# A change to a kernel

A Trainium2 kernel in raw Bass. Each change is traced through the code before it is run; then its result is given, and at the end why.

## The inputs

From the reference program:

~~~python
D_MODEL = 1024
BATCH = 1
SEQ = 256
DEPTH = 2
HEAD_DIM = 64
ROPE_THETA = 10000.0
Q_BLOCK = 128
LN_EPS = 1e-5
A_HEADS = 4
A_KV_RANK = 128
A_IDX_HEADS = 4
A_IDX_DIM = 64
A_TOPK_MAX = 256
B_HEADS = 4
B_BLOCK = 256
B_TOPK_BLOCKS = 3
C_HEADS = 8
C_KV_HEADS = 2
C_WINDOW = 128
N_BRANCH = 3
A_W = A_HEADS * HEAD_DIM
B_W = B_HEADS * HEAD_DIM
C_W = C_HEADS * HEAD_DIM
MIX_W = A_W + B_W + C_W
IN_SIZES = (A_W, A_KV_RANK, A_IDX_HEADS * A_IDX_DIM, A_IDX_DIM, A_IDX_HEADS,
            B_W, B_W, B_W,
            C_W, C_KV_HEADS * HEAD_DIM, C_KV_HEADS * HEAD_DIM,
            N_BRANCH * D_MODEL)
N_IN = sum(IN_SIZES)
N_EXPERTS = 16
N_GROUPS = 4
EXPERTS_PER_GROUP = N_EXPERTS // N_GROUPS
TOP_K = 2
D_EXPERT = 512
DN_ALPHA = (2 * DEPTH) ** 0.25
DN_BETA = (8 * DEPTH) ** -0.25
CHUNK = 64
N_BRANCHES = 3
BRANCH_WIDTH = 512
SB_HEADS = 8
SB_HEAD_DIM = BRANCH_WIDTH // SB_HEADS
CONV_CHANNELS = BRANCH_WIDTH
CONV_WIDTH = 31
GLA_HEADS = 4
GLA_GATE_RANK = 16
def setup_inputs(seed=0):
    out = dict(first_inputs(seed))
    for name, value in second_inputs(seed + 1).items():
        if name != "x":
            out[name + "_2"] = value
    return out
def setup_inputs(seed=0):
    import zlib
    import numpy as np
    out = dict(_drawn_inputs(seed))
    spreads = {}
    factors = {'c_sinks': 4.986, 'conv_ln_b_2': 4.765, 'gla_b_alpha_2': 8.0}
    for name, (base, spread) in spreads.items():
        noise = np.random.default_rng([zlib.crc32(name.encode()), seed]).standard_normal(out[name].shape)
        drawn = base * np.exp(spread * noise) if base else spread * noise
        out[name] = __import__('jax').numpy.asarray(drawn.astype(out[name].dtype))
    for name, factor in factors.items():
        out[name] = (out[name] * factor).astype(out[name].dtype)
    return out
~~~

## The kernel

This version passes the check below. Parts that the changes do not touch are left out, as marked.

~~~python
from contextlib import ExitStack
import concourse.bass as bass
from concourse import mybir
F32 = mybir.dt.float32
F32R = mybir.dt.float32r
I32 = mybir.dt.int32
ALU = mybir.AluOpType
ACT = mybir.ActivationFunctionType
AX = mybir.AxisListType
P = 128
DM = 1024
TT = 2
DEPTH = 2
DH = 64
# ... lines 15 to 21 left out
RING = 3
UNIT = 2048
HALF = UNIT // 2
AHEAD = 5
# ... lines 26 to 40 left out
FB = DFF // 256
# ... lines 42 to 56 left out
    def value(self, scale=1, more=0):
        v = self.const * scale + more
        for reg, step in self.terms:
            v = reg * (step * scale) + v
        return v
# ... lines 62 to 64 left out
    def slot(self, n):
        return self.const % n
# ... lines 67 to 99 left out
    for i, (grp, tt) in enumerate(groups):
        here = dict(grp=grp, tt=tt, n=i)
        last = i == len(groups) - 1
# ... lines 103 to 121 left out
PLAN1, T_AFTER_MIX1 = plan_mixer1()
# ... lines 123 to 143 left out
    t, g, s, steps, fills, done = 4, 2, 0, [], {("proj", 0): 0}, 0
# ... lines 145 to 257 left out
    earlier = np.where(k < q, 0.0, NEG)
# ... lines 259 to 263 left out
    parts = {
        "ident": np.eye(P),
        "mask_causal": np.concatenate([zero, causal], axis=1),
        "mask_window": np.concatenate([band, causal], axis=1),
        "mask_earlier": np.concatenate([zero, earlier], axis=1),
        "rope": np.concatenate([rope[0], rope[1]], axis=1),
# ... lines 270 to 282 left out
def build(nc, d, const_at, stacks=2):
    d_const, out = d["shape_constants"], d["out_0_dram"]
    n_const = d_const.shape[1]
    with ExitStack() as ctx:
        def sb(name, shape, dt=F32, scope=ctx):
            return scope.enter_context(nc.sbuf_tensor(name, shape, dt))
        def sem(name):
            return ctx.enter_context(nc.semaphore(name))
        g_bank = [ctx.enter_context(nc.psum_tensor(f"g_bank{i}", [P, 512], F32)) for i in range(4)]
# ... lines 292 to 295 left out
        w_hi = sb("w_hi", [P, RING, UNIT], F32R)
        w_lo = sb("w_lo", [P, RING, UNIT], F32R)
# ... lines 298 to 300 left out
        gains = sb("gains", [P, 2, DM])
# ... lines 302 to 306 left out
        mean_sq = sb("mean_sq", [P, TT, 2])
# ... lines 308 to 372 left out
        ffn_y = sb("ffn_y", [P, TT, DM], scope=ffn)
        ffn_junk = sb("ffn_junk", [P, DM], scope=ffn)
        ffn_silu = sb("ffn_silu", [P, TT, 256], scope=ffn)
        ffn_hid = sb("ffn_hid", [P, TT, 256], scope=ffn)
        ffn_t_hi = sb("ffn_t_hi", [P, 2, 2, TT * P], F32R, scope=ffn)
        ffn_t_lo = sb("ffn_t_lo", [P, 2, 2, TT * P], F32R, scope=ffn)
        w_end_hi = sb("w_end_hi", [P, UNIT], F32R, scope=ffn)
        w_end_lo = sb("w_end_lo", [P, UNIT], F32R, scope=ffn)
# ... lines 381 to 399 left out
        mix_y = gate2[:, :, 2 * DM:3 * DM]
        mix_junk = proj[:, 1, 3 * DM:4 * DM]
# ... lines 402 to 429 left out
        hi_ready, lo_ready, w_used = sem("hi_ready"), sem("lo_ready"), sem("w_used")
        g_free = [sem(f"g_free{i}") for i in range(4)]
# ... lines 432 to 439 left out
        gate_ready, merged_ready, var_ready, rstd_ready, out_ready, row_out = (
            sem(n) for n in ("gate_ready", "merged_ready", "var_ready", "rstd_ready", "out_ready", "row_out"))
# ... lines 442 to 463 left out
        tile_up_ready, tile_silu_ready, tile_hid_ready, tile_t_ready = (
            sem(n) for n in ("tile_up_ready", "tile_silu_ready", "tile_hid_ready", "tile_t_ready"))
# ... lines 466 to 470 left out
        def unit_is_used(eng, u):
            eng.wait_ge(w_used, u.value(2, 2 * RING + 2))
        def half_is_split(u, h):
            nc.tensor.wait_ge(lo_ready, u.value(2, 2 * RING + 1 + h))
        def split_hi(u, h, skipped=0):
            place = u + h // 2
            nc.scalar.wait_ge(w_used, u.value(2, 1 + h - 2 * RING * skipped))
            nc.scalar.wait_ge(landed[half_slot(u, h)], place.turn(RING).value(32, 32))
            nc.scalar.activation(half_of(w_hi, u, h), half_of(w_raw, u, h), ACT.Copy).then_inc(hi_ready, 1)
        def split_lo(u, h):
            nc.vector.wait_ge(hi_ready, u.value(2, 1 + h))
            nc.vector.tensor_tensor(half_of(w_lo, u, h), half_of(w_raw, u, h), half_of(w_hi, u, h).bitcast(F32),
                                    ALU.subtract).then_inc(lo_ready, 1)
        ASIDE, END = (w_aside_hi, w_aside_lo), (w_end_hi, w_end_lo)
# ... lines 485 to 494 left out
            def ahead(u, k=0):
                split(u, 2 * k + AHEAD)
                split(u, 2 * k + AHEAD + 1)
            return ahead
        def mm3(dst, a_hi, a_lo, b_hi, b_lo, first, last):
            nc.tensor.matmul(dst, a_hi, b_hi, start=first, stop=False)
            nc.tensor.matmul(dst, a_hi, b_lo, start=False, stop=False)
            return nc.tensor.matmul(dst, a_lo, b_hi, start=False, stop=last)
        def g_wait(f):
            nc.tensor.wait_ge(g_free[f.slot(4)], f.turn(4).value(1, 1))
            return g_bank[f.slot(4)]
# ... lines 506 to 552 left out
        def norm_first(src, dst, tt, gain, gains_at, times=1):
# ... lines 554 to 561 left out
            for kq in range(2):
                cols = slice(kq * 512, (kq + 1) * 512)
# ... lines 564 to 566 left out
        def norm_second(dst, tt, norm, bias, halves=range(2)):
# ... lines 568 to 570 left out
            for kq in halves:
                cols = slice(kq * 512, (kq + 1) * 512)
# ... lines 573 to 596 left out
        def ffn_fills(f):
            return [[f + (4 + 2 * tt + nb) for nb in range(2)] for tt in range(TT)]
        s_tiles = [s_bank[:, tt * 512:(tt + 1) * 512] for tt in range(TT)]
        def first_tiles(f):
# ... lines 601 to 606 stand in the diff
            at = layer1(l, rho)
            return dict(u=at["u"] + U_LAYER, g=at["g"] + G_LAYER, t=at["t"] + T_LAYER, s=at["s"] + S_LAYER)
        def group_steps(part):
            if part == "start":
# ... lines 611 to 650 left out
        def _(sp):
            sp.dma_start(const[:, 0:P], d_const[:, 0:P]).then_inc(const_in, 16)
            sp.dma_start(x[:, 0, :], d["x"][:, 0:P, :].rearrange("a p n -> p (a n)")).then_inc(x_in, 16)
            def load(u, src, n=512, k=4):
                s = u.slot(RING)
                dst = w_raw[:, s, :].rearrange("p (k n) -> p k n", k=k)[:, :, 0:n]
# ... lines 657 to 718 left out
                    def down(u, w, j):
                        src = d[f"{w}_w_down_2"][bass.ds(l, 1), bass.ds(j * 256, 256), :]
                        load(u, src.rearrange("a (k p) n -> p (a k) n", p=P), DM, 2)
# ... lines 722 to 832 left out
        def _(act):
# ... lines 834 to 878 left out
            for l in range(DEPTH):
# ... lines 880 to 926 left out
                for st in PLAN1:
# ... lines 928 to 932 left out
                    elif kind == "gate":
# ... lines 934 to 936 left out
                        if half and h:
                            unit_is_used(act, u + k)
                            for tt in range(TT):
                                b = (f + (12 + 2 * n + tt)).slot(4)
                                act.activation(gate[:, tt, n * 512:(n + 1) * 512], g_bank[b][:, :], ACT.Tanh, scale=0.5).then_inc(g_free[b], 1)
# ... lines 942 to 950 left out
                    elif kind == "exp":
# ... lines 952 to 955 left out
                        for h in range(4):
                            act.activation(pr[:, h, :], sc[:, h, :], ACT.Exp, bias=neg_max[:, i % 2, h:h + 1],
                                           accum_out=row_sum[:, i % 2, h:h + 1])
# ... lines 959 to 968 left out
                for k in range(4):
                    ahead(u + 22, k)
                    if k == 2:
# ... lines 972 to 989 stand in the diff
                    rnd = done + r
# ... lines 991 to 1002 left out
            for l in range(DEPTH):
                first, mixer, second = layer2(l, done)
                def in_root(i, n, junk):
                    act.wait_ge(x_ready, 3 * l + (2 * DEPTH + 1 + i))
                    for tt in range(TT):
                        act.activation(junk, x[:, tt, :], ACT.Square, scale=DM ** -0.5, accum_out=mean_sq[:, tt, 0:1])
                        act.drain()
                    act.sem_inc(square_ready, 1)
                    act.wait_ge(var_ready, At(8 + n, (l, 11)).value(1, 1))
                    act.activation(rstd_in[:, :], rstd_in[:, :], ACT.Sqrt)
# ... lines 1013 to 1023 stand in the diff
                def feed_forward(at, i, n, w, t_next):
                    u, f, t = at["u"], at["g"], at["t"]
                    in_root(i, n, ffn_junk[:, :])
                    def silu_tile(tt, bank):
                        act.activation(ffn_silu[:, tt, :], bank[:, 0:256], ACT.Silu, scale=rstd_in[:, tt:tt + 1])
# ... lines 1029 to 1058 left out
                    d9, d10, end = u + (U_FFN - 2), u + (U_FFN - 1), u + U_FFN
                    t10, fills = t + (2 + 2 * FB), ffn_fills(f)
# ... lines 1061 to 1068 left out
                    for h in range(2):
                        split_hi_to(END, d10, h)
# ... lines 1071 to 1073 left out
                    act.drain().then_inc(tile_silu_ready, 1)
                    hid_tile(t10, 0, 1)
# ... lines 1076 to 1083 stand in the diff
                    silu_tile(1, s_tiles[1])
                    act.drain().then_inc(up_silu_ready, 1)
                    hid_tile(t10 + 1, 1, 1)
                    split_hi(end, 2)
                    act.activation(root_of[:, :], c("ones", 0, 1), ACT.Sqrt)
# ... lines 1089 to 1096 stand in the diff
                    split_hi(end, 4)
                feed_forward(first, 0, 0, 0, mixer["t"])
                u, f, t = mixer["u"], mixer["g"], mixer["t"]
                in_root(1, 3, mix_junk)
                def proj_out(i, fill):
                    blk = PROJ2_ORDER[i]
                    unit_is_used(act, u + UNITS2.index(("proj", i, 1)))
                    for tt in range(TT):
                        b = (f + (fill + tt)).slot(4)
                        act.activation(proj[:, tt, blk * 512:(blk + 1) * 512], g_bank[b][:, :],
                                       {4: ACT.Sigmoid, 7: ACT.Silu}.get(blk, ACT.Copy),
                                       scale=rstd_in[:, tt:tt + 1]).then_inc(g_free[b], 1)
# ... lines 1109 to 1118 left out
                for st in PLAN2:
# ... lines 1120 to 1124 left out
                    elif kind == "lr_out":
                        unit_is_used(act, u + UNITS2.index(("lr", 0, 0)))
                        b = (f + st["fill"]).slot(4)
                        act.activation(lr_t[:, :], g_bank[b][0:16, 0:TT * P], ACT.Copy).then_inc(g_free[b], 1)
                        act.drain().then_inc(lr_t_ready, 1)
                        act.sem_inc(g_free[(f + (st["fill"] + 1)).slot(4)], 1)
# ... lines 1131 to 1152 left out
                    elif kind == "gate_out":
# ... lines 1154 to 1157 left out
                        for tt in range(TT):
                            b = (f + (st["fill"] + tt)).slot(4)
                            act.activation(gate2[:, tt, n * 512:(n + 1) * 512], g_bank[b][:, :], ACT.Tanh,
                                           scale=rstd_half[:, tt:tt + 1]).then_inc(g_free[b], 1)
# ... lines 1162 to 1200 left out
                    elif kind == "gla_q":
                        tf = t + st["t"]
                        act.wait_ge(t_ready, tf.value(1, 1))
                        for v in range(2):
                            act.activation(lin_qt[:, v, :, :], t_bank[tf.slot(2)][:, :].rearrange("p (h n) -> p h n", h=2), ACT.Copy,
                                           scale=c("chunk_of", v, v + 1))
# ... lines 1207 to 1222 left out
                    elif kind == "gla_out":
# ... lines 1224 to 1233 left out
                        for tt in range(TT):
                            for h in range(4):
                                act.activation(gla_o[:, tt, h * P:(h + 1) * P], gla_o[:, tt, h * P:(h + 1) * P], ACT.Copy,
                                               scale=mean_sq8[:, tt, h:h + 1])
# ... lines 1238 to 1247 left out
                split_hi(u + 37, 0)
                ahead(u + 35)
                act_xt(t + (T_AFTER_MIX2 + 4), 2, MERGED[1])
                end, fills = u + 39, mix_fills(f)
                split_hi(u + 38, 1)
# ... lines 1253 to 1266 stand in the diff
                feed_forward(second, 2, 8, 1, None if l == DEPTH - 1 else layer2(l + 1, done)[0]["t"])
        @block.tensor
        def _(pe):
            pe.sem_inc(w_used, 2 * RING)
# ... lines 1271 to 1282 left out
            def idle_products(bank, n):
                for _ in range(n):
                    pe.transpose(bank[:, 0:P], ident, ident)
            def x_quads(t, rows_before, tt, idle=0):
                for kq in range(2):
                    if kq == 0:
                        idle_products(t_wait(t + 2 * tt), idle)
                    pe.wait_ge(row_ready, rows_before + (2 * tt + kq + 1))
                    bank = t_wait(t + (2 * tt + kq))
                    for j in range(4):
                        last = pe.transpose(bank[:, j * P:(j + 1) * P], x[:, tt, (4 * kq + j) * P:(4 * kq + j + 1) * P], ident)
                    last.then_inc(t_ready, 1)
            for l in range(DEPTH):
# ... lines 1296 to 1298 left out
                if l == 0:
                    idle_products(t_wait(t), 10)
# ... lines 1301 to 1304 left out
                for tt in range(TT):
                    bank = g_wait(f + tt)
                    if tt == 0:
                        idle_products(bank, 8 if l else 24)
                    for half in range(2):
                        uu = u + half
# ... lines 1311 to 1421 left out
                def merged_quads(blk):
                    pe.wait_ge(merged_ready, 2 * l + (blk + 1))
                    for tt in range(TT):
                        bank = t_wait(t + (T_AFTER_MIX1 + 2 * blk + tt))
# ... lines 1426 to 1428 left out
                def out_unit(half, blk, tts):
                    uu = u + (26 + 2 * half + blk)
                    s = uu.slot(RING)
                    for h in range(2):
                        half_is_split(uu, h)
                        for tt in tts:
                            ff = f + (36 + 2 * blk + tt)
                            bank = g_bank[ff.slot(4)] if half or h else g_wait(ff)
                            for k in (2 * h, 2 * h + 1):
                                kk = 4 * half + k
                                last = mm3(bank[:, :], xt_hi[:, kk, tt * P:(tt + 1) * P], xt_lo[:, kk, tt * P:(tt + 1) * P],
                                           w_hi[:, s, k * 512:(k + 1) * 512], w_lo[:, s, k * 512:(k + 1) * 512], kk == 0, kk == 7)
                        if TT - 1 in tts:
                            last.then_inc(w_used, 1)
                    return last
                for blk in range(2):
                    for half in range(2):
                        uu = u + (22 + 2 * blk + half)
                        s = uu.slot(RING)
                        for h in range(2):
                            half_is_split(uu, h)
                            br, first, stop = ((h, True, True), (2, h == 0, h == 1))[half]
                            for tt in range(TT):
                                ff = f + (24 + 6 * blk + 2 * br + tt)
                                bank = g_wait(ff) if first else g_bank[ff.slot(4)]
                                for k in (2 * h, 2 * h + 1):
                                    kk = 8 * half + k
                                    last = mm3(bank[:, :], xt_hi[:, kk, tt * P:(tt + 1) * P], xt_lo[:, kk, tt * P:(tt + 1) * P],
                                               w_hi[:, s, k * 512:(k + 1) * 512], w_lo[:, s, k * 512:(k + 1) * 512],
                                               first and k == 2 * h, stop and k == 2 * h + 1)
                            last.then_inc(w_used, 1)
                        if blk == 1 and half == 0:
                            merged_quads(0)
# ... lines 1462 to 1481 stand in the diff
                    part = slice(tt * P, (tt + 1) * P)
                    for k in range(8):
                        last = mm3(s_bank[0:NE, part], wr_hi[:, k, :], wr_lo[:, k, :], xt_hi[:, k, part], xt_lo[:, k, part], k == 0, k == 7)
                last.then_inc(s_ready, 1)
                pe.wait_ge(router_t_ready, l + 1)
                bank = t_wait(t + (T_AFTER_MIX1 + 8))
# ... lines 1488 to 1491 left out
                idle_products(g_wait(spare), 16)
                pe.wait_ge(in_grp_ready, l + 1)
                bank = t_wait(t + (T_AFTER_MIX1 + 9))
# ... lines 1495 to 1497 left out
                idle_products(g_wait(spare), 18)
                R = rounds_loop(pe, 1, l + 1)
                with pe.Fori(0, R) as r:
                    at_r = in_round(l, done + r)
                    rnd = done + r
                    def run(part, g):
                        count = plus(At(0, (rnd, 16)), 0, g, 4)
                        for what, e, half, place in walk(part, at_r, g):
                            if what == "gather":
                                src = g if part == "start" else g + 1
                                pe.wait_ge(first_onehot_ready if part == "start" else onehot_ready, done + l + (r + 1))
# ... lines 1509 to 1541 left out
                            else:
# ... lines 1543 to 1549 left out
                                for h in range(2):
                                    half_is_split(place, h)
                                    if what == "down":
                                        for nb in range(2):
                                            kk, c0 = 2 * half + h, h * DM + nb * 512
# ... lines 1555 to 1566 left out
                    for groups in (range(NG - 1), (NG - 1,)):
                        pe.wait_ge(y_ready, 4 * rnd + (groups[-1] + 1))
                        for i in range(4):
                            tt, nb = i // 2, i % 2
# ... lines 1571 to 1581 left out
            for l in range(DEPTH):
# ... lines 1583 to 1590 left out
                def first_units(u, src, t, i, n_xt, bank_of):
                    if l == 0 and i == 0:
                        idle_products(t_wait(t), 64)
                    if l + i == 0:
                        xt_quads(src, t, i, 0)
                    for tt in range(TT):
                        bank = bank_of(tt)
                        for half in range(2):
                            uu = u + half
                            s = uu.slot(RING)
                            pe.wait_ge(xt_ready, XT_ALL2 * l + (2 * 10 + n_xt + 2 * tt + half + 1))
                            for h in range(2):
# ... lines 1603 to 1607 left out
                                if tt == TT - 1:
                                    last.then_inc(w_used, 1)
                                elif half == 1 and h == 0:
                                    xt_quads(src, t, i, 1)
                def feed_forward(at, i, w, n_xt, nxt):
                    u, f, t, s0 = at["u"], at["g"], at["t"], at["s"]
                    q0 = At(w * FB, (l, 2 * FB))
                    def gate_up(uj, sj, halves=(0, 1), tts=range(TT), homes=(None, None)):
                        if halves[0] == 0 and tts[0] == 0:
                            s_wait(sj)
                        for half in halves:
                            uu = uj + half
                            s = uu.slot(RING)
                            hi, lo = (a[:, :] for a in homes[half]) if homes[half] else (w_hi[:, s, :], w_lo[:, s, :])
                            for h in range(2):
                                half_is_split(uu, h)
                                for tt in tts:
                                    for k in (2 * h, 2 * h + 1):
                                        kk = 4 * half + k
                                        last = mm3(s_bank[:, tt * 512:(tt + 1) * 512], xt_hi[:, kk, tt * P:(tt + 1) * P],
                                                   xt_lo[:, kk, tt * P:(tt + 1) * P], hi[:, k * 512:(k + 1) * 512],
                                                   lo[:, k * 512:(k + 1) * 512], kk == 0, kk == 7)
                                if tts[-1] == TT - 1:
                                    last.then_inc(w_used, 1)
# ... lines 1632 to 1655 stand in the diff
                        else:
                            pe.wait_ge(tile_hid_ready, 2 * l + (w + 1))
# ... lines 1658 to 1662 left out
                    first_units(u, ffn_y, t, i, n_xt, lambda tt: g_wait(f + tt)[:, :])
# ... lines 1664 to 1673 left out
                    d9, d10, q9, q10 = u + (U_FFN - 2), u + (U_FFN - 1), q0 + (FB - 2), q0 + (FB - 1)
                    for tt in range(TT):
# ... lines 1676 to 1678 left out
                        down(d9, q9, False, False, ((tt, 0),))
                        hid_t(t + (2 + 2 * FB), q10, (tt,))
# ... lines 1681 to 1689 stand in the diff
                    return qk_t[64 * half:64 * half + 64, blk, a:a + n]
                def branch_quads(j, tj):
# ... lines 1692 to 1697 left out
                first_units(u, mix_y, t, 1, 4, lambda tt: g_wait(f + tt)[:, :])
                for st in PLAN2:
# ... lines 1700 to 1702 left out
                    elif kind == "unit":
                        uu = u + st["k"]
                        s = uu.slot(RING)
                        for h in range(2):
                            half_is_split(uu, h)
                            bank = g_bank[(f + st["fill"]).slot(4)] if h else g_wait(f + st["fill"])
# ... lines 1709 to 1711 left out
                            last.then_inc(w_used, 1)
# ... lines 1713 to 1829 left out
                for blk in range(2):
                    for j, br in enumerate(BRANCH2_ORDER):
                        uu = u + (29 + 3 * blk + j)
                        s = uu.slot(RING)
                        pe.wait_ge(xt_ready, XT_ALL2 * l + (2 * 10 + 9 + j))
                        for h in range(2):
                            half_is_split(uu, h)
                            for tt in range(TT):
                                ff = f + (32 + 6 * blk + 2 * j + tt)
                                bank = g_bank[ff.slot(4)] if h else g_wait(ff)
# ... lines 1840 to 1843 left out
                            last.then_inc(w_used, 1)
# ... lines 1845 to 1849 left out
                def out_unit(half, blk, tts):
                    uu = u + (35 + 2 * half + blk)
                    s = uu.slot(RING)
                    hi, lo = (a[:, :] for a in ASIDE) if (half, blk) == (0, 1) else (w_hi[:, s, :], w_lo[:, s, :])
                    for h in range(2):
                        half_is_split(uu, h)
                        for tt in tts:
                            ff = f + (44 + 2 * blk + tt)
                            bank = g_bank[ff.slot(4)] if half or h else g_wait(ff)
                            for k in (2 * h, 2 * h + 1):
                                kk = 4 * half + k
                                last = mm3(bank[:, :], xt_hi[:, kk, tt * P:(tt + 1) * P], xt_lo[:, kk, tt * P:(tt + 1) * P],
                                           hi[:, k * 512:(k + 1) * 512], lo[:, k * 512:(k + 1) * 512], kk == 0, kk == 7)
                        if TT - 1 in tts:
                            last.then_inc(w_used, 1)
                    return last
                pe.wait_ge(xt_ready, XT_ALL2 * l + (2 * 10 + 12))
                out_unit(0, 0, (0, 1))
# ... lines 1868 to 1874 stand in the diff
                xt_quads(ffn_y, second["t"], 2, 0)
                out_unit(1, 1, (1,))
                feed_forward(second, 2, 1, 13, None if l == DEPTH - 1 else (ffn_y, layer2(l + 1, done)[0]["t"], 0, 0, l + 1))
        @block.vector
        def _(dve):
# ... lines 1880 to 1889 left out
            def rope(src, lo, heads):
                dst = rot[:, :, lo:lo + heads * DH].rearrange("p t (h d) -> p t h d", d=DH)
# ... lines 1892 to 1916 left out
            def norm_in(dst, layer, i, tt, kq, gain=gains[:, 0, :]):
# ... lines 1918 to 1920 left out
                cols = slice(kq * 512, (kq + 1) * 512)
                dve.tensor_tensor(dst[:, tt, cols], x[:, tt, cols], gain[:, cols], ALU.mult).then_inc(normed_ready, 1)
            rho = dve.alloc_register("rounds_done_dve")
            dve.reg_mov(rho, 0)
            for l in range(DEPTH):
# ... lines 1926 to 2045 left out
                for blk in range(2):
                    for half in range(2):
# ... lines 2048 to 2050 left out
                        for br in ((0, 1) if half == 0 else (2,)):
                            for tt in range(TT):
# ... lines 2053 to 2056 left out
                                dve.scalar_tensor_tensor(out=m_ if br == 0 else gated[:, tt, :], in0=g_, scalar=1.0, in1=g_bank[b][:, :],
                                                         op0=ALU.add, op1=ALU.mult).then_inc(g_free[b], 1)
# ... lines 2059 to 2061 left out
                        if blk == 1 and half == 0:
                            dve_xt(t + T_AFTER_MIX1, At(8, (l, 16)), 2, MERGED[0])
# ... lines 2064 to 2071 stand in the diff
                            dve.wait_ge(wo_ready, 2 * l + (blk + 1))
                        else:
                            unit_is_used(dve, u + (28 + blk))
                        b = (f + (36 + 2 * blk + tt)).slot(4)
                        xs = x[:, tt, blk * 512:(blk + 1) * 512]
                        dve.scalar_tensor_tensor(out=xs, in0=xs, scalar=2 * ALPHA, in1=g_bank[b][:, :], op0=ALU.mult,
                                                 op1=ALU.add).then_inc(g_free[b], 1)
                        row_stats(x, tt, blk)
                        if tt and blk == 0:
# ... lines 2081 to 2089 stand in the diff
                aff_t = t_bank[tf.slot(2)][:, 0:TT * NE].rearrange("p (a b) -> p a b", a=TT)
                dve.tensor_tensor(sel[:, :, :], aff_t, b_router[:, :].unsqueeze(1).to_broadcast([P, TT, NE]), ALU.add)
# ... lines 2092 to 2121 left out
                def make_onehot():
# ... lines 2123 to 2126 left out
                        if g == 0:
                            dve.drain().then_inc(first_onehot_ready, 1)
# ... lines 2129 to 2135 stand in the diff
                    dve.tensor_scalar(grp_score[:, :, :], in_grp[:, :, :], 1.0, -NEG, ALU.subtract, ALU.mult)
                    dve.drain()
# ... lines 2138 to 2154 left out
                with dve.Fori(0, R) as r:
                    at_r = in_round(l, done + r)
                    rnd = done + r
                    def run(part, g):
                        count, held = plus(At(0, (rnd, 16)), 0, g, 4), []
                        for what, e, half, place in walk(part, at_r, g):
                            if last_down(part, what, e):
                                held.append(place)
                            elif half is not None:
                                ahead(place)
                                if what == "up" and half == 1:
# ... lines 2166 to 2168 left out
                                    dve.scalar_tensor_tensor(out=hid[:, e % 2, :], in0=g_bank[b][:, :],
                                                             scalar=comb_slot[:, bass.ds(g * EPG + e, 1)], in1=silu_g[:, e % 2, :],
                                                             op0=ALU.mult, op1=ALU.mult).then_inc(g_free[b], 1)
# ... lines 2172 to 2200 left out
                    for i in range(4):
                        tt, nb = i // 2, i % 2
# ... lines 2203 to 2205 left out
                        dve.tensor_tensor(a_, a_, g_bank[b][:, :], ALU.add).then_inc(g_free[b], 1)
# ... lines 2207 to 2231 left out
            for l in range(DEPTH):
                first, mixer, second = layer2(l, done)
                def in_root(n, sq):
                    dve.wait_ge(square_ready, 15 * l + (sq + 1))
                    dve.tensor_scalar(rstd_in[:, :], mean_sq[:, :, 0:1].rearrange("p a b -> p (a b)"), RMS_EPS, None, ALU.add)
                    dve.drain()
# ... lines 2238 to 2256 stand in the diff
                        cols = slice(nb * 512, (nb + 1) * 512)
                        dve.scalar_tensor_tensor(out=x[:, tt, cols], in0=dst[:, tt, cols], scalar=rstd[:, tt:tt + 1], in1=x[:, tt, cols],
                                                 op0=ALU.mult, op1=ALU.add)
                        if nxt is None:
                            dve.drain().then_inc(row_out, 1)
                        else:
                            dst_next, layer, i_next, t_next, n_xt = nxt
                            norm_in(dst_next, layer, i_next, tt, nb)
                    if tt == TT - 1:
                        dve.drain().then_inc(x_ready, 1)
# ... lines 2267 to 2269 left out
                def feed_forward(at, n, sq, i, w, nxt):
# ... lines 2271 to 2276 left out
                    def hid_tile(tf, q, tt, b):
                        dve.wait_ge(ffn_hi_ready, q.value(2, tt + 1))
                        part = slice(tt * P, (tt + 1) * P)
                        dve.tensor_tensor(ffn_t_lo[:, b, :, part], t_bank[tf.slot(2)][:, 0:256].rearrange("p (a b) -> p a b", a=2),
                                          ffn_t_hi[:, b, :, part].bitcast(F32), ALU.subtract).then_inc(t_free[tf.slot(2)], 1)
# ... lines 2282 to 2288 left out
                    def hid_t(tj, q):
                        for tt in range(TT):
                            hid_tile(tj + tt, q, tt, 0)
                        dve.drain().then_inc(ffn_t_ready, 1)
# ... lines 2293 to 2295 left out
                    for fill in range(4):
                        dve.sem_inc(g_free[(f + fill).slot(4)], 1)
# ... lines 2298 to 2310 left out
                    d9, d10, end = u + (U_FFN - 2), u + (U_FFN - 1), u + U_FFN
                    t10, q10, fills = t + (2 + 2 * FB), q0 + (FB - 1), ffn_fills(f)
# ... lines 2313 to 2325 left out
                    hid_tile(t10, q10, 0, 1)
                    dve.drain().then_inc(tile_t_ready, 1)
# ... lines 2328 to 2334 stand in the diff
                    dve.sem_inc(s_free, 1)
                    hid_tile(t10 + 1, q10, 1, 1)
                    dve.drain().then_inc(ffn_t_ready, 1)
                    split_lo(end, 2)
# ... lines 2339 to 2345 stand in the diff
                feed_forward(first, 0, 0, 0, 0, (mix_y, l, 1, mixer["t"], 4))
# ... lines 2347 to 2486 left out
                for pad in (30, 31):
                    dve.sem_inc(g_free[(f + pad).slot(4)], 1)
                for blk in range(2):
                    for j, br in enumerate(BRANCH2_ORDER):
# ... lines 2491 to 2501 left out
                        for tt in range(TT):
# ... lines 2503 to 2507 left out
                            dve.scalar_tensor_tensor(out=m_ if j == 0 else tmp, in0=g_, scalar=1.0, in1=g_bank[b][:, :],
                                                     op0=ALU.add, op1=ALU.mult).then_inc(g_free[b], 1)
# ... lines 2510 to 2517 left out
                end, fills, nxt = u + 39, mix_fills(f), (ffn_y, l, 2, second["t"], 20)
                split_lo(u + 38, 1)
# ... lines 2520 to 2530 stand in the diff
def kernel(**inputs):
# ... lines 2532 to 2546 left out
~~~

## The check

Each version is built for the chip and then run in the instruction-level simulator with its race detector on. The run must end, and the outputs must be finite and agree with the reference within bounds. A version can fail by a data race, a semaphore race, a deadlock, NaN or inf, wrong values, a read of memory that it has not written, or a refusal by the build. The simulator fills memory that was never written with NaN and refuses most reads of bytes that still belong to an earlier tile.

## Change 1, to the kernel above

~~~diff
--- before.py
+++ after.py
@@ -601,6 +601,8 @@
             return [g_bank[(f + tt).slot(4)] for tt in range(TT)]
         def mix_fills(f):
             return [[f + (44 + 2 * nb + tt) for nb in range(2)] for tt in range(TT)]
+        def out_at(l, i):
+            return 8 * l + (0, 3, 5)[i]
         def fence(eng):
             eng.sem_inc(fences[eng.engine], 1)
         def in_round(l, rho):
@@ -972,18 +974,20 @@
                         act_xt(t + T_AFTER_MIX1, 2, MERGED[0])
                 ahead(u + 26)
                 act_xt(t + (T_AFTER_MIX1 + 2), 2, MERGED[1])
-                ahead(u + 27)
-                split_hi(u + 28, AHEAD)
+                split_hi(u + 29, 1)
                 for tt in range(TT):
                     tile_root(tt, At(tt, (l, 4)))
+                    if tt == 0:
+                        split_hi(u + 30, 0)
                     act_xt(t + (T_AFTER_MIX1 + 4 + 2 * tt), 2, TILE[tt])
                 act.preload_act_table_set("sigmoid_and_others")
-                for h in range(2, 4):
+                for h in range(1, 3):
                     split_hi(u + 30, h)
                 act.wait_ge(s_ready, (at["s"] + (S_LAYER - 1)).value(1, 1))
                 act.activation(router_t[:, :], s_bank[0:NE, 0:TT * P], ACT.Sigmoid).then_inc(s_free, 1)
                 act.drain().then_inc(router_t_ready, 1)
-                split_hi(u + 30, 4)
+                for h in range(3, 5):
+                    split_hi(u + 30, h)
                 R = rounds_loop(act, 1, l + 1)
                 with act.Fori(0, R) as r:
                     at_r = in_round(l, done + r)
@@ -1013,11 +1017,10 @@
                     act.drain().then_inc(rstd_ready, 1)
                     act.activation(rstd_half[:, :], rstd_in[:, :], ACT.Copy, scale=0.5)
                     act.drain()
-                def squares(tt, fills, junk, factor):
-                    for nb in range(2):
-                        act.activation(junk[:, nb * 512:(nb + 1) * 512], g_bank[fills[tt][nb].slot(4)][:, :], ACT.Square,
-                                       scale=DM ** -0.5 / factor, accum_out=mean_sq[:, tt, nb:nb + 1])
-                        act.drain().then_inc(square_ready, 1)
+                def square(tt, nb, fills, junk, factor):
+                    act.activation(junk[:, nb * 512:(nb + 1) * 512], g_bank[fills[tt][nb].slot(4)][:, :], ACT.Square,
+                                   scale=DM ** -0.5 / factor, accum_out=mean_sq[:, tt, nb:nb + 1])
+                    act.drain().then_inc(square_ready, 1)
                 def root(tt, n):
                     act.wait_ge(var_ready, At(8 + n + tt, (l, 11)).value(1, 1))
                     act.activation(rstd[:, tt:tt + 1], rstd[:, tt:tt + 1], ACT.Sqrt).then_inc(rstd_ready, 1)
@@ -1076,8 +1079,9 @@
                     split_hi(end, 0, 1)
                     act.activation(root_of[:, :], c("ones", 0, 1), ACT.Sqrt)
                     split_hi(end, 1, 1)
-                    act.wait_ge(out_ready, 3 * l + (i + 1))
-                    squares(0, fills, ffn_junk[:, :], 0.5)
+                    for nb in range(2):
+                        act.wait_ge(out_ready, out_at(l, i) + nb + 1)
+                        square(0, nb, fills, ffn_junk[:, :], 0.5)
                     root(0, n + 1)
                     act.preload_act_table_set("silu_and_others")
                     unit_is_used(act, u + (U_FFN - 3))
@@ -1089,8 +1093,10 @@
                     if t_next is not None:
                         act_xt(t_next, 2, [(0, 0), (0, 1)])
                     split_hi(end, 3)
+                    act.wait_ge(out_ready, out_at(l, i) + 3)
+                    square(1, 0, fills, ffn_junk[:, :], 0.5)
                     unit_is_used(act, d10)
-                    squares(1, fills, ffn_junk[:, :], 0.5)
+                    square(1, 1, fills, ffn_junk[:, :], 0.5)
                     root(1, n + 1)
                     if t_next is not None:
                         act_xt(t_next + 2, 2, [(1, 0), (1, 1)])
@@ -1253,14 +1259,16 @@
                 for h in range(2):
                     split_hi(end, h, 1)
                 act.activation(root_of[:, :], c("ones", 0, 1), ACT.Sqrt)
-                act.wait_ge(out_ready, 3 * l + 2)
-                squares(0, fills, mix_junk, 1.0)
+                for nb in range(2):
+                    act.wait_ge(out_ready, out_at(l, 1) + nb + 1)
+                    square(0, nb, fills, mix_junk, 1.0)
                 root(0, 6)
                 split_hi(end, 2)
                 act_xt(second["t"], 2, [(0, 0), (0, 1)])
                 split_hi(end, 3)
-                unit_is_used(act, u + 38)
-                squares(1, fills, mix_junk, 1.0)
+                for nb in range(2):
+                    unit_is_used(act, u + (37 + nb))
+                    square(1, nb, fills, mix_junk, 1.0)
                 root(1, 6)
                 act_xt(second["t"] + 2, 2, [(1, 0), (1, 1)])
                 split_hi(end, 4)
@@ -1462,20 +1470,21 @@
                 pe.wait_ge(xt_ready, 10 * l + 7)
                 out_unit(0, 0, (0, 1))
                 merged_quads(1)
-                out_unit(0, 1, (0, 1))
+                out_unit(0, 1, (0,))
                 pe.wait_ge(xt_ready, 10 * l + 8)
                 out_unit(1, 0, (0,)).then_inc(wo_ready, 1)
                 out_unit(1, 1, (0,)).then_inc(wo_ready, 1)
+                out_unit(0, 1, (1,))
                 out_unit(1, 0, (1,))
+                x_quads(t + (T_AFTER_MIX1 + 4), 8 * l + 4, 0)
                 out_unit(1, 1, (1,))
                 pe.wait_ge(router_split, 2)
                 spare = in_round(l, done)["g"]
                 for tt in range(TT):
                     if tt:
                         idle_products(g_wait(spare), 20)
-                    x_quads(t + (T_AFTER_MIX1 + 4), 8 * l + 4, tt)
-                    if tt:
-                        idle_products(g_wait(spare), 11)
+                        x_quads(t + (T_AFTER_MIX1 + 4), 8 * l + 4, tt)
+                        idle_products(g_wait(spare), 5)
                     pe.wait_ge(xt_ready, 10 * l + (9 + tt))
                     if tt == 0:
                         s_wait(at["s"] + (S_LAYER - 1))
@@ -1632,24 +1641,35 @@
                         if halves[-1] == 1 and tts[-1] == TT - 1:
                             pe.sem_inc(s_ready, 1)
                         return last
-                    def down(uu, q, first_, last_, parts=((0, 0), (1, 0), (0, 1), (1, 1)), b=0):
+                    def down(uu, q, first_, last_, parts=((0, 0), (1, 0), (0, 1), (1, 1))):
                         s = uu.slot(RING)
-                        hi, lo = (a[:, :] for a in END) if b else (w_hi[:, s, :], w_lo[:, s, :])
-                        if b == 0 or parts[0][0]:
-                            pe.wait_ge(ffn_t_ready, q.value(1, 1))
-                        else:
-                            pe.wait_ge(tile_t_ready, 2 * l + (w + 1))
+                        pe.wait_ge(ffn_t_ready, q.value(1, 1))
                         for tt, k in parts:
                             half_is_split(uu, k)
                             for nb in range(2):
                                 fi = f + (4 + 2 * tt + nb)
                                 bank = g_wait(fi) if first_ and k == 0 else g_bank[fi.slot(4)]
                                 c0 = k * DM + nb * 512
-                                last = mm3(bank[:, :], ffn_t_hi[:, b, k, tt * P:(tt + 1) * P], ffn_t_lo[:, b, k, tt * P:(tt + 1) * P],
-                                           hi[:, c0:c0 + 512], lo[:, c0:c0 + 512], first_ and k == 0, last_ and k == 1)
+                                last = mm3(bank[:, :], ffn_t_hi[:, 0, k, tt * P:(tt + 1) * P], ffn_t_lo[:, 0, k, tt * P:(tt + 1) * P],
+                                           w_hi[:, s, c0:c0 + 512], w_lo[:, s, c0:c0 + 512], first_ and k == 0, last_ and k == 1)
                             if tt == TT - 1:
                                 last.then_inc(w_used, 1)
-                        return last
+                    def down_end(tt):
+                        if tt == 0:
+                            pe.wait_ge(tile_t_ready, 2 * l + (w + 1))
+                        else:
+                            pe.wait_ge(ffn_t_ready, q10.value(1, 1))
+                        part = slice(tt * P, (tt + 1) * P)
+                        for nb in range(2):
+                            for k in range(2):
+                                half_is_split(d10, k)
+                                c0 = k * DM + nb * 512
+                                last = mm3(g_bank[(f + (4 + 2 * tt + nb)).slot(4)][:, :], ffn_t_hi[:, 1, k, part], ffn_t_lo[:, 1, k, part],
+                                           w_end_hi[:, c0:c0 + 512], w_end_lo[:, c0:c0 + 512], False, k == 1)
+                            if tt and nb:
+                                last.then_inc(w_used, 2)
+                            else:
+                                last.then_inc(out_ready, 1)
                     def hid_t(tj, q, tts=range(TT)):
                         if tts[-1] == TT - 1:
                             pe.wait_ge(ffn_hid_ready, q.value(1, 2))
@@ -1681,9 +1701,7 @@
                         down(d9, q9, False, False, ((tt, 1),))
                         if tt and nxt is not None:
                             xt_quads(*nxt)
-                        last = down(d10, q10, False, True, ((tt, 0), (tt, 1)), 1)
-                        if tt == 0:
-                            last.then_inc(out_ready, 1)
+                        down_end(tt)
                 feed_forward(first, 0, 0, 0, (mix_y, mixer["t"], 1, 0))
                 u, f, t = mixer["u"], mixer["g"], mixer["t"]
                 def head2(blk, half, a, n):
@@ -1868,7 +1886,7 @@
                 merged_quads(1)
                 out_unit(0, 1, (0,))
                 pe.wait_ge(xt_ready, XT_ALL2 * l + (2 * 10 + 13))
-                out_unit(1, 0, (0,))
+                out_unit(1, 0, (0,)).then_inc(out_ready, 1)
                 out_unit(1, 1, (0,)).then_inc(out_ready, 1)
                 out_unit(0, 1, (1,))
                 out_unit(1, 0, (1,))
@@ -2064,8 +2082,7 @@
                     dve.drain().then_inc(merged_ready, 1)
                 ahead(u + 26)
                 dve_xt(t + (T_AFTER_MIX1 + 2), At(10, (l, 16)), 2, MERGED[1])
-                ahead(u + 27)
-                split_lo(u + 28, AHEAD)
+                split_lo(u + 29, 1)
                 for tt in range(TT):
                     for blk in range(2):
                         if tt == 0:
@@ -2081,9 +2098,11 @@
                             dve_xt(t + (T_AFTER_MIX1 + 4), At(12, (l, 16)), 2, TILE[0])
                     norm_first(x, x, tt, gains[:, 0, :], 64 * l + 32, times=2)
                     norm_second(x, tt, At(tt, (l, 4)), gains[:, 1, :])
+                    if tt == 0:
+                        split_lo(u + 30, 0)
                 dve.drain().then_inc(x_ready, 1)
                 dve_xt(t + (T_AFTER_MIX1 + 6), At(14, (l, 16)), 2, TILE[1])
-                for h in range(2, 4):
+                for h in range(1, 3):
                     split_lo(u + 30, h)
                 tf = t + (T_AFTER_MIX1 + 8)
                 dve.wait_ge(t_ready, tf.value(1, 1))
@@ -2129,7 +2148,8 @@
                     dve.drain().then_inc(onehot_ready, 1)
                     dve.tensor_scalar(place[:, :, :], place[:, :, :], float(-P), None, ALU.add)
                 make_onehot()
-                split_lo(u + 30, 4)
+                for h in range(3, 5):
+                    split_lo(u + 30, h)
                 def combination():
                     aff_b = b_router[:, :].unsqueeze(1).to_broadcast([P, TT, NE])
                     dve.tensor_tensor(sel[:, :, :], aff[:, :, :], aff_b, ALU.add)
@@ -2238,19 +2258,22 @@
                     dve.reciprocal(rstd_in[:, :], rstd_in[:, :]).then_inc(var_ready, 1)
                     dve.wait_ge(rstd_ready, At(8 + n, (l, 11)).value(1, 1))
                     fence(dve)
-                def row_returned(tt, n, sq, dst, fills, factor, times, nxt):
+                def row_returned(tt, i, u_last, n, sq, dst, fills, factor, times, nxt):
                     def scaled(nb):
                         cols = slice(nb * 512, (nb + 1) * 512)
-                        b = fills[tt][nb].slot(4)
-                        dve.tensor_tensor(dst[:, tt, cols], g_bank[b][:, :], gains[:, 1, cols], ALU.mult).then_inc(g_free[b], 1)
+                        return dve.tensor_tensor(dst[:, tt, cols], g_bank[fills[tt][nb].slot(4)][:, :], gains[:, 1, cols], ALU.mult)
                     dve.wait_ge(square_ready, 15 * l + (sq + 2 * tt + 1))
-                    scaled(0)
+                    scaled(0).then_inc(g_free[fills[tt][0].slot(4)], 1)
+                    if tt == 0:
+                        dve.wait_ge(out_ready, out_at(l, i) + 2)
+                    else:
+                        unit_is_used(dve, u_last)
+                    scaled(1)
                     dve.wait_ge(square_ready, 15 * l + (sq + 2 * tt + 2))
                     dve.scalar_tensor_tensor(out=rstd[:, tt:tt + 1], in0=mean_sq[:, tt, 0:1], scalar=RMS_EPS * (times / factor) ** 2,
                                              in1=mean_sq[:, tt, 1:2], op0=ALU.add, op1=ALU.add)
-                    dve.drain()
+                    dve.drain().then_inc(g_free[fills[tt][1].slot(4)], 1)
                     dve.reciprocal(rstd[:, tt:tt + 1], rstd[:, tt:tt + 1]).then_inc(var_ready, 1)
-                    scaled(1)
                     dve.drain()
                     dve.wait_ge(rstd_ready, At(8 + n + tt, (l, 11)).value(1, 1))
                     for nb in range(2):
@@ -2328,7 +2351,7 @@
                     for h in range(2):
                         split_lo(end, h)
                     dve.wait_ge(post_in, 48 * l + (16 * i + 16))
-                    row_returned(0, n + 1, sq + 1, ffn_y, fills, 0.5, 1, nxt)
+                    row_returned(0, i, d10, n + 1, sq + 1, ffn_y, fills, 0.5, 1, nxt)
                     dve.wait_ge(up_silu_ready, q10.value(1, 1))
                     hidden_tile(1, s_tiles[1])
                     dve.drain().then_inc(ffn_hid_ready, 1)
@@ -2339,7 +2362,7 @@
                     if nxt is not None:
                         next_xt(0, nxt)
                     split_lo(end, 3)
-                    row_returned(1, n + 1, sq + 1, ffn_y, fills, 0.5, 1, nxt)
+                    row_returned(1, i, d10, n + 1, sq + 1, ffn_y, fills, 0.5, 1, nxt)
                     if nxt is not None:
                         next_xt(1, nxt)
                     split_lo(end, 4)
@@ -2520,11 +2543,11 @@
                 for h in range(2):
                     split_lo(end, h)
                 dve.wait_ge(post_in, 48 * l + 32)
-                row_returned(0, 6, 6, mix_y, fills, 1.0, 2, nxt)
+                row_returned(0, 1, u + 38, 6, 6, mix_y, fills, 1.0, 2, nxt)
                 split_lo(end, 2)
                 next_xt(0, nxt)
                 split_lo(end, 3)
-                row_returned(1, 6, 6, mix_y, fills, 1.0, 2, nxt)
+                row_returned(1, 1, u + 38, 6, 6, mix_y, fills, 1.0, 2, nxt)
                 next_xt(1, nxt)
                 split_lo(end, 4)
                 feed_forward(second, 8, 10, 2, 1, None if l == DEPTH - 1 else (ffn_y, l + 1, 0, layer2(l + 1, done)[0]["t"], 0))
~~~

### Trace

1. The diff, hunk by hunk.
- `out_at(l, i)`: new base for `out_ready`, 8 per layer, offsets 0, 3, 5.
- ACT stack 1: the `split_hi` calls are regrouped around `tile_root`; touches `w_used`, `hi_ready`.
- `squares` becomes `square(tt, nb, ...)`, one `g_bank` per call.
- ACT `feed_forward` and mixer 2: one wait per bank on `out_ready` or `w_used`.
- PE stack 1: `out_unit(0, 1)` is split by tile, and `x_quads` of tile 0 moves earlier.
- PE `down` loses `b`; new `down_end` loops `nb` outside `k` and increments `out_ready`, and `w_used` by 2.
- PE mixer 2: one more `out_ready`.
- DVE stack 1: the `split_lo` calls are regrouped as on ACT.
- `row_returned`: `scaled(1)` moves up, with new waits, and its `g_free` increment moves to a drain.

2. Is the order of splits kept in stack 1? A call `(u, h)` is half number 2u+h, as `hi_ready` waits on `u.value(2, 1 + h)`. Relative to 2u:
- Old: `ahead(u+26)` gives 57, 58; `ahead(u+27)` 59, 60; `(u+28, 5)` 61; `(u+30, 2..3)` 62, 63; then 64.
- New: 57, 58; `(u+29, 1)` 59; `(u+30, 0)` 60; `h` 1, 2 give 61, 62; `h` 3, 4 give 63, 64.
- DVE has the same new list. Every half appears once, in order, on both engines.

3. Can the new PE order starve a split? `w_used` starts at 6. `split_hi` of half n waits for `w_used >= n+1`, that is n−5 halves used, halves up to n−6. `out_unit(half, blk)` is unit 26+2·half+blk and increments only when tile 1 is in `tts`.
- `(0,0,(0,1))` releases halves 52, 53.
- Tile 0 then needs units 27, 28, 29, halves 54 to 59, all resident. Half 58 needs 52 used, half 59 needs 53 used. Both are met.
- Tile 1 releases 27, 28, 29 in that order, so the count still names the right half.
- Half 60 needs 54, released in `out_unit(0, 1, (1,))`, which needs only splits already done and its bank. Half 60 is slot of unit 30, the slot of unit 27 (RING 3), first half. That half has been read by both tiles at that increment.
- `xt_ready` 10l+8 comes from `act_xt`/`dve_xt` of `MERGED[1]`, which stand before split 59 on both engines. No cycle.

4. The moved `x_quads(..., 0)` waits on `row_ready` 8l+5 and 8l+6, before `out_unit(1, 1, (1,))`. DVE's tile 0 needs `wo_ready` twice, given earlier on PE, then `norm_first`/`norm_second`, which pair with `tile_root(0)` on ACT right after split 59. `split_lo(u+30, 0)` follows on DVE and needs `split_hi(u+30, 0)`, which follows `tile_root(0)` and needs half 54, already released. The increments of `row_ready` are in lines left out; the waited values are unchanged. DVE tile 1, blk 0 waits for unit 28, which PE finishes before `x_quads`. Its `dve_xt(TILE[0])` needs those transposes, now earlier. ACT's `act_xt` of `TILE[0]` writes `xt_hi` tile-0 columns while `out_unit(1, 1, (1,))` reads columns `P:2P`; the last tile-0 reader, `out_unit(1, 1, (0,))`, precedes the transposes on PE whose `t_ready` gates the write. Step 5 turns to stack 2.

5. `out_ready` counts. `down_end(0)` gives 2, `down_end(1)` gives 1 at nb 0. Mixer gives 2. Per layer 3+2+3 = 8, with bases 0, 3, 5. For l=0: first FFN values 1, 2, 3; mixer 4, 5; second FFN 6, 7, 8. For l=1: 9 to 16. ACT waits `out_at + nb + 1` and `+3`; these match. All increments sit on PE matmuls, which the Trainium skill, TensorE: Matmul & The Clock Gate, states complete in program order. `w_used += 2` at the end of `down_end(1)` replaces two single increments; `unit_is_used(d10)` waits for both. Split `(end, 2)` with `skipped` 0 wants `w_used >= 2·end+3`, i.e. halves up to 2·end−4, which belongs to `d9`. `(end, 3)` needs 2·end−3, also `d9`. `(end, 4)` needs the first half of `d10` and stands after `unit_is_used(d10)`. No wait is stranded.

6. Accumulation in `down_end`: each bank gets k=0 then k=1, `start` False, `stop` at k=1, on its own bank opened by an earlier `down`. The sum is the same.

7. The reads of the nb=1 bank. In the old code `scaled(1)` came after `dve.wait_ge(square_ready, 15 * l + (sq + 2 * tt + 2))`, so ACT's `Square` of that bank had drained. New order on DVE:
- wait `square_ready` ≥ sq+2tt+1 (square nb 0 done), `scaled(0)`;
- `dve.wait_ge(out_ready, out_at(l, i) + 2)`;
- `scaled(1)`, reading `g_bank[fills[tt][1].slot(4)][:, :]`;
- only then the wait on sq+2tt+2.

ACT, l=0, i=0, tt=0: after square nb 0, `act.wait_ge(out_ready, 2)`, then `act.activation(..., g_bank[fills[0][1].slot(4)][:, :], ACT.Square, ...)`. Both engines are released by the same value 2 and read the same bank, fill f+5, on all 128 partitions. Does anything order them? DVE's only prior wait on ACT is for square nb 0; ACT's square nb 1 waits on nothing from DVE. The Trainium skill, PSUM — Partial Sum Buffer, states that any two engines on one bank and quadrant at once collide, a ScalarE read with a VectorE read included, and that readers then get wrong data. The two accesses are unordered.

8. The same holds for tt=1: both engines wait on `unit_is_used(d10)` and read fill f+7. In the mixer both wait on `out_at(l,1)+2` (fill f+46), then on `u+38` (fill f+47). That is six unordered pairs per layer.

9. Remaining places. Moving `g_free` of the nb=1 bank to the drain after the second `square_ready` wait protects the next PE write from both readers, but not the readers from each other. Bank nb 0: `scaled(0)` follows square nb 0, ordered. Mixer `square(1, 0)` waits for `u+37`, whose tile-1 `out_unit(1, 0, (1,))` completes fill f+45; correct. No buffer grows.

10. Weighing. Splits, counts and waits close without a cycle or a stranded value. The one fault is step 7: ScalarE and VectorE read one PSUM bank with no semaphore between them, present on every schedule and first met in the first feed-forward of stack 2. The residual doubt is whether the detector flags a read against a read; the check lists PSUM bank conflicts as races. The forecast is a data race on `g_bank[fills[0][1].slot(4)]`.

Verdict before the run: it fails with a data race (chance of passing: 17 in 100).

### Result

The version failed with a data race.

~~~text
PsumBankConflict: PSUM bank conflict (core 0): Activation READ(g_bank1) and the earlier DVE READ(g_bank1) both use PSUM bank 1, partitions 0-31, and nothing orders them: the earlier instruction is DVE instruction #1315 and engine Activation is only synchronized with DVE instructions through #1311.
Prior Instruction I-23045 : DVE TensorTensor wait:S[out_ready]>=2 out=[dt.float32@ffn_y_set+512:[[2048, 128], [1, 512]]] in=[dt.float32@g_bank1_set:[[512, 128], [1, 512]], dt.float32@gains_set+1536:[[2048, 128], [1, 512]]] op=AluOpType.mult 
Current Instruction I-6267 : ACT Activation wait:S[out_ready]>=2 out=[dt.float32@ffn_junk_set+512:[[1024, 128], [1, 512]], dt.float32@mean_sq_set+1:[[4, 128], [1, 1]]] in=[dt.float32@g_bank1_set:[[512, 128], [1, 512]], 0, 0.0625, 0] func=ActivationFunctionType.Square 
~~~

## Trying a fix

Step 7 found this: DVE `TensorTensor` is `scaled(1)`, ACT `Activation` is `square(0, 1)`, both released by `out_ready` >= 2 on `g_bank1`. The second `square_ready` wait must precede `scaled(1)`. Both callers share `row_returned`, so one move covers step 8's pairs too.

~~~diff
--- before.py
+++ after.py
@@ -2269,6 +2269,6 @@
                     else:
                         unit_is_used(dve, u_last)
+                    dve.wait_ge(square_ready, 15 * l + (sq + 2 * tt + 2))
                     scaled(1)
-                    dve.wait_ge(square_ready, 15 * l + (sq + 2 * tt + 2))
                     dve.scalar_tensor_tensor(out=rstd[:, tt:tt + 1], in0=mean_sq[:, tt, 0:1], scalar=RMS_EPS * (times / factor) ** 2,
                                              in1=mean_sq[:, tt, 1:2], op0=ALU.add, op1=ALU.add)
~~~

ACT increments `square_ready` on the drain behind each `Square`, so `scaled(1)` now reads the bank after ACT has left it, for both tiles and in the mixer. No count changes. ACT's second square waits only on PE, so no cycle arises, and the drain that frees the bank still follows both readers. The risk left is a second fault hidden behind this one, in the regrouped splits, `down_end` or the moved `x_quads`; steps 2 to 6 find none. Chance of passing: 86 in 100.

The patched version passed the check.

The run confirms the order in the simulator and was not made on a chip. The patch cures the fault and keeps the per-bank squares. It gives up the overlap of `scaled(1)` with the second `Square`. The two DVE waits before it are now implied by `square_ready`. `scaled(1)` could also stand after the `reciprocal`, as before the change, but only if the `g_free` increment of its bank moved with it, for instance back onto it or onto the drain behind it: the drain that now carries the increment stands ahead of the `reciprocal` and would free the bank before the read. The regrouped splits passed only together with the rest.

## Why change 1 failed

The deciding rule comes from the Trainium skill, PSUM — Partial Sum Buffer: two engines on one bank and quadrant at once collide, reads against reads included. Before the change the wait for the second `square_ready` increment, which sits on the `act.drain()` after the `Square`, stood ahead of `scaled(1)`.

A run on a chip can go wrong: that page reports a collision error and wrong data for overlapping readers, and one increment releases both reads (not run on a chip).

The trace in hindsight. Step 7 decided it, and it holds: it named both reads and the wait they share. One clause of step 10 is false: it says that the check lists PSUM bank conflicts as races, while the check as printed names a data race and a semaphore race and no bank conflict.

The first result settles the doubt in step 10: the detector flags a ScalarE read against a VectorE read. The other pairs of step 8, five in layer 0 and six in layer 1, were not reported, as the run stopped first; the one moved wait in `row_returned` orders them all.

Step 4 rested on left-out lines (the `row_ready` increments, `act_xt`, `norm_second`), and step 6 on earlier `down` calls, some of them left out. The patched version keeps every other line of the change and passed, which supports steps 2 to 6 in the simulator.

To carry over. When a VectorE or ScalarE read of a PSUM bank moves earlier, list every access by another engine, read or write, to the same quadrants of that bank, and find the semaphore wait, direct or through a chain, that orders the two. Two readers that wait on the same matmul increment are by that wait ordered after the producer, not after each other.
